# A change to a kernel

A Trainium2 kernel in raw Bass. Each change is traced through the code before it is run; then its result is given, and at the end why.

## The inputs

From the reference program:

~~~python
D_MODEL = 1024
BATCH = 1
SEQ = 256
DEPTH = 2
CHUNK = 64
Q_BLOCK = 128
N_MIXERS = 2
ATTN_HEADS = 8
ATTN_HEAD_DIM = D_MODEL // (2 * ATTN_HEADS)
ALIBI_MAX_BIAS = 8.0
MLSTM_INNER = 2 * D_MODEL
MLSTM_HEADS = 4
MLSTM_HEAD_DIM = MLSTM_INNER // MLSTM_HEADS
MLSTM_CONV = 4
QKV_BLOCK = 4
FFN_DENSE = ((8 * D_MODEL // 3 + 127) // 128) * 128
N_EXPERTS = 8
TOP_K = 2
FFN_EXPERT = 7 * D_MODEL // 2
N_ATTN_LAYERS = (DEPTH + 1) // 2
N_MLSTM_LAYERS = DEPTH // 2
NORM_EPS = 1e-6
kernel_name = 'hybrid_diffattn_mlstm_moe_trunk'
_drawn_inputs = setup_inputs
def setup_inputs(seed: int = 0) -> dict:
    key = jax.random.key(seed)
    ks = jax.random.split(key, 32)
    f32 = jnp.float32
    D, NA, NM = D_MODEL, N_ATTN_LAYERS, N_MLSTM_LAYERS
    DI, NH, DA = MLSTM_INNER, MLSTM_HEADS, ATTN_HEAD_DIM
    G = DI // QKV_BLOCK
    def nrm(k, shape, scale):
        return jax.random.normal(k, shape, f32) * scale
    b_gate = jnp.concatenate([nrm(ks[19], (NM, NH), 0.1),
                              jnp.linspace(3.0, 6.0, NH, dtype=f32)[None, :] + nrm(ks[20], (NM, NH), 0.1)], axis=-1)
    return {
        'x': nrm(ks[0], (BATCH, SEQ, D), 1.0),
        'c': nrm(ks[1], (BATCH, D), 1.0),
        'mod_w': nrm(ks[2], (DEPTH, D, 6 * D), D ** -0.5),
        'mod_b': nrm(ks[3], (DEPTH, 6 * D), 0.02),
        'norm_g': 1.0 + nrm(ks[4], (DEPTH, 4, D), 0.05),
        'attn_w_in': nrm(ks[5], (NA, D, 3 * D), D ** -0.5),
        'attn_w_out': nrm(ks[6], (NA, D, D), D ** -0.5),
        'attn_lambda': nrm(ks[7], (NA, 4, DA), 0.1),
        'attn_subln': 1.0 + nrm(ks[8], (NA, 2 * DA), 0.05),
        'ffn_w_gate': nrm(ks[9], (NA, D, FFN_DENSE), D ** -0.5),
        'ffn_w_up': nrm(ks[10], (NA, D, FFN_DENSE), D ** -0.5),
        'ffn_w_down': nrm(ks[11], (NA, FFN_DENSE, D), FFN_DENSE ** -0.5),
        'mlstm_w_in': nrm(ks[12], (NM, D, 2 * DI), D ** -0.5),
        'mlstm_conv_w': nrm(ks[13], (NM, MLSTM_CONV, DI), MLSTM_CONV ** -0.5),
        'mlstm_conv_b': nrm(ks[14], (NM, DI), 0.02),
        'mlstm_w_q': nrm(ks[15], (NM, G, QKV_BLOCK, QKV_BLOCK), QKV_BLOCK ** -0.5),
        'mlstm_w_k': nrm(ks[16], (NM, G, QKV_BLOCK, QKV_BLOCK), QKV_BLOCK ** -0.5),
        'mlstm_w_v': nrm(ks[17], (NM, G, QKV_BLOCK, QKV_BLOCK), QKV_BLOCK ** -0.5),
        'mlstm_w_gate': nrm(ks[18], (NM, 3 * DI, 2 * NH), (3 * DI) ** -0.5),
        'mlstm_b_gate': b_gate,
        'mlstm_skip': 1.0 + nrm(ks[21], (NM, DI), 0.05),
        'mlstm_norm': 1.0 + nrm(ks[22], (NM, DI), 0.05),
        'mlstm_w_out': nrm(ks[23], (NM, DI, D), DI ** -0.5),
        'moe_w_router': nrm(ks[24], (NM, D, N_EXPERTS), D ** -0.5),
        'moe_b_router': nrm(ks[25], (NM, N_EXPERTS), 0.01),
        'moe_w_gate': nrm(ks[26], (NM, N_EXPERTS, D, FFN_EXPERT), D ** -0.5),
        'moe_w_up': nrm(ks[27], (NM, N_EXPERTS, D, FFN_EXPERT), D ** -0.5),
        'moe_w_down': nrm(ks[28], (NM, N_EXPERTS, FFN_EXPERT, D), FFN_EXPERT ** -0.5),
    }
def setup_inputs(seed=0):
    import zlib
    import numpy as np
    out = dict(_drawn_inputs(seed))
    spreads = {}
    factors = {}
    for name, (base, spread) in spreads.items():
        noise = np.random.default_rng([zlib.crc32(name.encode()), seed]).standard_normal(out[name].shape)
        drawn = base * np.exp(spread * noise) if base else spread * noise
        out[name] = __import__('jax').numpy.asarray(drawn.astype(out[name].dtype))
    for name, factor in factors.items():
        out[name] = (out[name] * factor).astype(out[name].dtype)
    return out
~~~

## The kernel

This version passes the check below. Parts that the changes do not touch are left out, as marked.

~~~python
from contextlib import ExitStack
import concourse.bass as bass
from concourse import mybir
ALU = mybir.AluOpType
ACT = mybir.ActivationFunctionType
F32 = mybir.dt.float32
I32 = mybir.dt.int32
U32 = mybir.dt.uint32
AX_X = mybir.AxisListType.X
P = 128
D = 1024
KT = D // P
S = 256
TT = S // P
HEADS, HD, DA = 8, 128, 64
FF = ((8 * D // 3 + 127) // 128) * 128
FT = FF // P
INNER = 2 * D
IT = INNER // P
MH, MD = 4, 512
MK = MD // P
CONV = 4
E = 8
# ... lines 24 to 29 left out
SLOTS = 7
SLOT = 4096
WC = 512
DK = SLOT // D
UB = 4
def chunk_plan():
    up = lambda m, j, n=WC: (m, j * WC, n, "pe")
    mod = lambda layer, j: (f"mod{layer}", j * WC, WC, "dve")
    plan = [mod(0, j) for j in range(4)]
    after = {0: [4, 5], 1: [6], 2: [7, 8], 3: [9], 4: [10], 5: [11]}
    for j in range(6):
        plan += [up("attn_in", j)] + [mod(0, m) for m in after[j]]
    plan += [("attn_out", k, DK, "pe") for k in range(0, KT, DK)]
    for j in range(6):
        n = min(WC, FF - j * WC)
        plan += [up("gate", j, n), up("up", j, n), mod(1, 2 * j), mod(1, 2 * j + 1)]
    k = 0
    for n in [4, 4, 4, 4, 2, 2, 2]:
        plan.append(("down", k, n, "pe"))
        k += n
    plan += [up("mlstm_in", j) for j in range(8)]
    plan += [("mlstm_out", k, DK, "pe") for k in range(0, IT, DK)]
# ... lines 52 to 54 left out
EC = 3 * FE // WC
assert NPRE % SLOTS == 0 and EC % SLOTS == 0
PRE_USES = NPRE // SLOTS
FILLS = {}
FILLS["attn"] = 1 + KT // 2
# ... lines 60 to 67 stand in the diff
        self.n = start
    def next(self, k=1):
        self.n += k
        return self.n
def trunk(nc, a, out):
    with ExitStack() as ctx:
        def sb(name, shape, dt=F32):
            return ctx.enter_context(nc.sbuf_tensor(name, shape, dt))
        def sem(name):
            return ctx.enter_context(nc.semaphore(name))
        ring = sb("ring", [P, SLOTS, SLOT])
        x = sb("x", [P, TT, D])
        hT = sb("hT", [P, KT, S])
# ... lines 81 to 95 left out
        qkv_blocks = sb("qkv_blocks", [P, 3, IT, 4])
        w_gates = sb("w_gates", [P, 3 * IT, 2 * MH])
        b_gates = sb("b_gates", [P, 2 * MH])
        w_router = sb("w_router", [P, KT, E])
        b_router = sb("b_router", [P, E])
# ... lines 101 to 148 left out
        rows = area(3 * P, after_acc).rearrange("p (r n) -> p r n", r=3)
        qT = area(2048, after_acc + 3 * P).rearrange("p (k s) -> p k s", k=KT)
        kT = area(2048).rearrange("p (k s) -> p k s", k=KT)
# ... lines 152 to 155 left out
        oT = area(2048).rearrange("p (k s) -> p k s", k=KT)
        dist = area(384)
        lam_in = area(4 * DA).rearrange("p (i n) -> p i n", i=4)
        hid = area(FT * S, after_acc).rearrange("p (k s) -> p k s", k=FT)
        PAD = CONV - 1
        xm = area(IT * (S + PAD), 0).rearrange("p (k s) -> p k s", k=IT)
        xc = area(IT * S).rearrange("p (k s) -> p k s", k=IT)
        k_in = area(IT * S).rearrange("p (k s) -> p k s", k=IT)
        v_in = area(TT * INNER).rearrange("p (t d) -> p t d", t=TT)
        vT2 = area(2 * S).rearrange("p (b s) -> p b s", b=2)
        m_share = at[0]
# ... lines 167 to 173 stand in the diff
        hx = ye
        y_sum = area(TT * D).rearrange("p (t d) -> p t d", t=TT)
        scat = area(TT * S).rearrange("p (t s) -> p t s", t=TT)
# ... lines 177 to 179 left out
        ps = ctx.enter_context(nc.psum_tensor("ps", [P, 8, 512], F32))
        cA, cB, cC = 0, P, 2 * P
        conv_w = lambda j, t: vecs[:, cA + j * IT + t:cA + j * IT + t + 1]
# ... lines 183 to 185 left out
        c_cols = vecs[:, cB:cB + KT]
        norm_g = lambda layer, i: vecs[:, cB + 8 + (layer * 4 + i) * KT:cB + 8 + (layer * 4 + i + 1) * KT]
        subln = vecs[:, cB + 72:cB + 73]
        mod_b = vecs[:, cC:cC + 96].rearrange("p (l n) -> p l n", l=2)
# ... lines 190 to 195 stand in the diff
        freed = sem("freed")
        u_full = sem("u_full")
        u_free = sem("u_free")
# ... lines 199 to 221 left out
        silu_ready = sem("silu_ready")
# ... lines 223 to 227 left out
        logf_ln = sem("logf_ln")
        logf_ready = sem("logf_ready")
# ... lines 230 to 235 stand in the diff
        route = sem("route")
        counts_ready = sem("counts_ready")
        sel_ready = sem("sel_ready")
        scat_full = sem("scat_full")
        scat_ready = sem("scat_ready")
        ye_ready = sem("ye_ready")
# ... lines 242 to 247 stand in the diff
        def weights(matrix, first, n):
            if matrix.startswith("mod"):
                w = a["mod_w"][int(matrix[3])]
            else:
                w = {"attn_in": a["attn_w_in"], "attn_out": a["attn_w_out"], "gate": a["ffn_w_gate"],
                     "up": a["ffn_w_up"], "down": a["ffn_w_down"], "mlstm_in": a["mlstm_w_in"],
# ... lines 254 to 257 left out
        def slot_up(s, n=WC):
            return ring[:, s, 0:KT * n].rearrange("p (k n) -> p k n", n=n)
        def slot_down(s, k=DK):
            return ring[:, s, 0:k * D].rearrange("p (k n) -> p k n", n=D)
        order = {(m, f): i for i, (m, f, n, r) in enumerate(PLAN)}
        read_by = []
        n_mod = n_down = n_y = 0
        for m, f, n, r in PLAN:
            j = f // WC
            if r == "dve":
                n_mod += 1
                read_by.append((acc_ready, n_mod))
            elif m == "attn_in":
                read_by.append((u_full, FILLS["attn"] + 2 * (j + 1)))
# ... lines 272 to 278 stand in the diff
            else:
                n_down += 1
                read_by.append((pe_read, n_down))
        def wait_chunk(eng, i):
            eng.wait_ge(landed[i % SLOTS], 16 * (i // SLOTS + 1))
        def expert_chunk(sp, e, c):
            s = c % SLOTS
            n_up = 2 * (FE // WC)
            if c < n_up:
                w = a["moe_w_gate"] if c % 2 == 0 else a["moe_w_up"]
                src = w[0][e].rearrange("(k p) n -> p k n", p=P)[:, :, (c // 2) * WC:(c // 2 + 1) * WC]
                sp.dma_start(slot_up(s), src).then_inc(landed[s], 16)
            else:
                j = c - n_up
# ... lines 293 to 298 stand in the diff
                    sp.wait_ge(*read_by[i - SLOTS])
                dst = slot_down(i % SLOTS, n) if m in ("attn_out", "down", "mlstm_out") else slot_up(i % SLOTS, n)
                sp.dma_start(dst, weights(m, f, n)).then_inc(landed[i % SLOTS], 16)
            with sp.Fori(0, E) as e:
                for c in range(EC):
                    sp.wait_ge(freed, e * EC + (c + 1))
                    expert_chunk(sp, e, c)
            sp.wait_ge(x_new, 4)
            sp.dma_start(out[0].rearrange("(t p) d -> p t d", p=P), x[:]).then_inc(stored, 16)
            sp.wait_ge(stored, 16)
        def pool_program(pool):
            steps = Count()
# ... lines 311 to 323 stand in the diff
            pool.affine_select(out=tri[:], in_=tri[:], compare_op=ALU.is_ge, fill=0.0, base=0,
                               pattern=[[1, P]], channel_multiplier=-1)
# ... lines 326 to 337 left out
            pool.iota(dist[:, P:3 * P], pattern=[[1, S]], base=-P, channel_multiplier=-1,
                      allow_small_or_imprecise_dtypes=True).then_inc(consts, 1)
            def power(n, src, dst, width):
                pool.wait_ge(var_ready, n)
                pool.tensor_tensor(dst, src, exponent[:, 0:width], ALU.pow).then_inc(rstd_ready, 1)
            power(1, var, rstd, TT)
            power(2, var16, rstd16, TT * HEADS)
            for n in range(3, 7):
# ... lines 346 to 352 stand in the diff
                pool.tensor_tensor(
                    bd[:, t % 2].rearrange("p m (g o) -> p m g o", o=4),
                    qkv_blocks[:, :, t, :].unsqueeze(2).broadcast_to([P, 3, P // 4, 4]),
                    block4[:].unsqueeze(1).unsqueeze(3).broadcast_to([P, 3, P // 4, 4]),
                    ALU.mult).then_inc(bd_ready, 1)
            for h in range(MH):
# ... lines 359 to 361 left out
        def act_program(act):
            steps = Count()
# ... lines 364 to 386 stand in the diff
                else:
                    act.wait_ge(x_new, n)
# ... lines 389 to 391 left out
            def normed_x(n, powers):
                act.wait_ge(rstd_ready, powers)
                for t in range(TT):
                    ins = act.activation(xn[:, t], x[:, t], ACT.Copy, scale=rstd[:, t:t + 1])
                ins.then_inc(xn_ready, 1)
            def squares_y(n):
# ... lines 398 to 401 left out
                for i in range(4):
                    ins = act.activation(junk(i), ps[:, 4 + i], ACT.Square, accum_out=sq_sum[:, i:i + 1])
# ... lines 404 to 409 stand in the diff
            normed_x(0, 1)
            def exps(h):
# ... lines 412 to 419 left out
            def move_aT(h):
# ... lines 421 to 423 left out
                act.activation(aT[:, h % 2], ps[:, 4 + h % 2, 0:384], ACT.Copy).then_inc(aT_ready, 1)
            def move_o(h):
                act.wait_ge(o_full, h + 1)
                act.activation(o_nat[:, :, h * HD:(h + 1) * HD],
                               ps[:, 6 + h % 2, 0:S].rearrange("p (t d) -> p t d", t=TT), ACT.Copy).then_inc(o_ready, 1)
# ... lines 429 to 439 left out
            for ft in range(FT):
                act.wait_ge(u_full, u + ft + 1)
                act.activation(hid[:, ft, :], ps[:, (u + ft) % UB, 0:S], ACT.Silu).then_inc(silu_ready, 1)
# ... lines 443 to 445 left out
            for j in range(4):
                act.wait_ge(conv_ready, j + 1)
                for t in range(4 * j, 4 * j + 4):
                    ins = act.activation(xc[:, t], xc[:, t], ACT.Silu, bias=conv_b(t))
# ... lines 450 to 453 left out
            for h in range(MH):
                act.wait_ge(rmax_ready, h + 1)
                b = h % 2
# ... lines 457 to 468 stand in the diff
            act.wait_ge(route, 1)
            act.activation(rt[:, :, 3, 1], rt[:, :, 3, 0], ACT.Exp).then_inc(route, 1)
            act.wait_ge(counts_ready, 1)
            act.wait_ge(hx_ready, 2)
            act.nop().then_inc(silu_moe, 2)
            act.nop().then_inc(turn_free, 2)
# ... lines 475 to 499 stand in the diff
            act.wait_ge(y_added, 1 + E)
            for t in range(TT):
# ... lines 502 to 514 stand in the diff
                with eng.Else():
                    body(e, P // 2)
                eng.nop()
        def pe_program(pe):
            u = Count()
            reads = Count()
            def bank():
                n = u.next()
                if n > UB:
                    pe.wait_ge(u_free, n - UB)
                return ps[:, (n - 1) % UB]
            def chunk(m, f, n=WC):
# ... lines 527 to 529 left out
            def mod_sum(layer, j, n):
                pe.wait_ge(acc_ready, n + 1)
                dst = ps[:, 7 if (layer == 1 or j < 4) else 6]
# ... lines 533 to 539 left out
            def transposes(src):
                for i in range(KT // 2):
# ... lines 542 to 546 left out
                    ins.then_inc(u_full, 1)
            def broadcast_gate(diagonals):
                pe.wait_ge(diag_ready, diagonals)
                for i in range(2):
                    b = bank()
                    pe.matmul(b, ones[:], scratch[:, i * 512:(i + 1) * 512], start=True, stop=True).then_inc(u_full, 1)
# ... lines 553 to 571 left out
            pe.wait_ge(consts, 1)
            pe.wait_ge(rows_loaded, 16 * 8)
# ... lines 574 to 576 left out
            ins.then_inc(u_full, 1)
# ... lines 578 to 582 left out
            pe.wait_ge(u_free, u.n)
            after = {0: [4, 5], 1: [6], 2: [7, 8], 3: [9], 4: [10], 5: [11]}
            for j in range(6):
                i = chunk("attn_in", j * WC)
                w = slot_up(i % SLOTS)
                for g in range(2):
# ... lines 589 to 595 left out
                    ins.then_inc(u_full, 1)
# ... lines 597 to 603 left out
            pe.wait_ge(u_free, u.n)
            pe.wait_ge(t_free, 2)
            def scores(h):
                for c in range(2):
# ... lines 608 to 610 left out
                    pe.matmul(b[:, P:3 * P], qT[r, h, P:2 * P], kT[r, h, :], start=True, stop=True).then_inc(u_full, 1)
# ... lines 612 to 637 left out
            pe.wait_ge(u_free, u.n)
# ... lines 639 to 641 left out
            pe.wait_ge(u_free, u.n)
            assert u.n == FILLS["ffn"], u.n
            pe.wait_ge(t_free, 3)
            for j in range(6):
                n = min(WC, FF - j * WC)
                ig, iu = chunk("gate", j * WC), chunk("up", j * WC)
                wg, wu = slot_up(ig % SLOTS, n), slot_up(iu % SLOTS, n)
                for c in range(n // P):
# ... lines 650 to 652 left out
                    ins.then_inc(u_full, 1)
# ... lines 654 to 661 left out
            pe.wait_ge(u_free, u.n - 2)
            first = 0
            chunks = []
            for n in [4, 4, 4, 4, 2, 2, 2]:
                chunks.append((first, n))
# ... lines 667 to 669 left out
            pe.wait_ge(u_free, u.n)
            def mlstm_in(j):
                i = chunk("mlstm_in", j * WC)
                w = slot_up(i % SLOTS)
                for g in range(2):
                    b = bank()
                    for c in range(2):
                        ins = up_tile(b[:, c * S:(c + 1) * S], w, 2 * g + c)
                    ins.then_inc(u_full, 1)
            for j in range(4):
                mlstm_in(j)
# ... lines 681 to 687 stand in the diff
                    for m, src in enumerate((xm[:, t, PAD:PAD + S], k_in[:, t], vT2[:, t % 2])):
                        ins = pe.matmul(ps[:, 4 + tt, 0:2 * MH], src[:, r], w_gates[:, m * IT + t, :],
                                        start=(t == 0 and m == 0), stop=(t == IT - 1 and m == 2))
                ins.then_inc(gates_full, 1)
            for t in range(IT):
# ... lines 693 to 695 left out
                xt = xm[:, t, PAD:PAD + S]
# ... lines 697 to 699 left out
                pe.matmul(b[:, S + P:2 * S], xt[:, P:S], blocks[:, 2], start=True, stop=True).then_inc(u_full, 1)
                b = bank()
                pe.matmul(b[:, 0:S], blocks[:, 0], xc[:, t], start=True, stop=True)
                pe.matmul(b[:, S:2 * S], blocks[:, 1], xc[:, t], start=True, stop=True).then_inc(u_full, 1)
# ... lines 704 to 709 left out
            pe.matmul(ps[:, 6, MH:2 * MH], tri[:], logf[:, 1], start=False, stop=True).then_inc(cum_full, 1)
# ... lines 711 to 713 left out
            def m_scores(h):
# ... lines 715 to 721 left out
                ins.then_inc(u_full, 1)
            def m_values(h, scored):
                w, wT = head_weights(h)
                pe.wait_ge(u_free, scored)
# ... lines 726 to 728 left out
                ins.then_inc(u_full, 1)
                pe.wait_ge(u_free, u.n)
                c = slice(h * MD, (h + 1) * MD)
                pe.matmul(ps[:, 6], wT[:, 0:P], v_in[:, 0, c], start=True, stop=True)
                pe.matmul(ps[:, 7], wT[:, P:2 * P], v_in[:, 0, c], start=True, stop=False)
                pe.matmul(ps[:, 7], wT[:, 2 * P:3 * P], v_in[:, 1, c], start=False, stop=True).then_inc(num_full, 1)
            def m_turn(h):
                pe.wait_ge(hh_ready, h + 1)
                for g in range(2):
                    b = bank()
                    for c in range(2):
                        for t in range(TT):
                            k = MK * h + 2 * g + c
                            ins = pe.transpose(b[:, c * S + t * P:c * S + (t + 1) * P], v_in[:, t, k * P:(k + 1) * P], ident[:])
                    ins.then_inc(u_full, 1)
# ... lines 744 to 758 stand in the diff
            pe.wait_ge(t_free, 6)
            for t in range(TT):
                for k in range(KT):
                    ins = pe.matmul(ps[:, 4 + t, 0:E], hT[:, k, t * P:(t + 1) * P], w_router[:, k, :],
                                    start=(k == 0), stop=(k == KT - 1))
# ... lines 764 to 767 left out
            pe.matmul(b[:, 0:E], tri_strict[:], chosen(0), start=True, stop=True)
            pe.matmul(b[:, E:2 * E], ones[:], chosen(0), start=True, stop=False)
            pe.matmul(b[:, E:2 * E], tri_strict[:], chosen(1), start=False, stop=True)
            pe.matmul(b[:, 2 * E:3 * E], ones[:], chosen(0), start=True, stop=False)
            pe.matmul(b[:, 2 * E:3 * E], ones[:], chosen(1), start=False, stop=True).then_inc(logits_full, 1)
            broadcast_gate(6)
            assert u.n == FILLS["moe"], u.n
            def expert(e, width):
                tiles, sw = shape_of(width)
# ... lines 777 to 781 left out
                for st in range(tiles):
                    for t in range(TT):
                        ins = pe.transpose(ps[:, 4, st * S + t * P:st * S + (t + 1) * P],
                                           selw[:, t, st * P:(st + 1) * P], ident[:])
                ins.then_inc(scat_full, 1)
                for i in range(KT // 2):
# ... lines 788 to 794 left out
                def step(n):
                    j, st = n // tiles, n % tiles
                    arrived(2 * j)
                    arrived(2 * j + 1)
                    if n >= 2:
# ... lines 800 to 809 stand in the diff
                    pe.wait_ge(hx_ready, step_count(e, n, tiles))
                    if n >= 2:
                        pe.wait_ge(turn_free, step_count(e, n - 2, tiles))
                    elif n == 0:
                        pe.wait_ge(scat_ready, e + 1)
                    for c in range(4):
                        ins = pe.transpose(ps[:, 6 + n % 2, c * P:(c + 1) * P], hx[:, n % 2, c * P:(c + 1) * P], ident[:])
                        if c == 0 and chunks_read:
                            ins.then_inc(freed, chunks_read)
                    ins.then_inc(turn_full, 2 // tiles)
                for n in range(EJ * tiles + 1):
                    if n < EJ * tiles:
                        step(n)
                    if n:
                        last_tile = n < EJ * tiles and n % tiles == tiles - 1
                        turn(n - 1, (4 if tiles == 1 and n == 1 else 2) if last_tile else 0)
# ... lines 826 to 847 stand in the diff
            pe.nop().then_inc(turn_full, 2)
            pe.wait_ge(counts_ready, 1)
            with pe.Fori(0, E) as e:
                by_width(pe, e, expert)
        def dve_program(dve):
# ... lines 853 to 860 left out
            def full():
                n = u.next()
                dve.wait_ge(u_full, n)
                return ps[:, (n - 1) % UB]
# ... lines 865 to 878 left out
            def emptied(ins):
                return ins.then_inc(u_free, 1)
            def variance(src, n_sums, sq):
                dve.wait_ge(sq_ready, sq)
                if n_sums == 2:
                    link(dve.tensor_tensor(var, sq_sum[:, 0:4:2], sq_sum[:, 1:4:2], ALU.add))
                    src = var
                dve.tensor_scalar(var, src, 1.0 / D, EPS, ALU.mult, ALU.add).then_inc(var_ready, 1)
# ... lines 887 to 900 left out
            def gate_rows():
                for i in range(2):
                    emptied(dve.tensor_copy(gate_bc[:, i * 512:(i + 1) * 512], full()))
                dve.wait_ge(u_free, u.n)
# ... lines 905 to 916 left out
                dve.tensor_tensor(x[:, t], x[:, t], scratch, ALU.add).then_inc(x_new, 1)
                xs.next()
# ... lines 919 to 925 stand in the diff
            link(dve.scalar_tensor_tensor(out=dist, in0=dist, scalar=-1.0, in1=dist, op0=ALU.mult, op1=ALU.max))
            dve.memset(dist[0:CHUNK, CHUNK:P], BIG)
# ... lines 928 to 938 left out
            dve.tensor_tensor(modc[:, 0, 0:16], ps[:, 7, 0:16], mod_b[:, 0, 0:16], ALU.add).then_inc(t_free, 1)
            dve.wait_ge(t_free, 1)
            link(dve.scalar_tensor_tensor(out=mul_c[:, 0], in0=modc[:, 0, 8:16], scalar=1.0, in1=norm_g(0, 0),
# ... lines 942 to 960 left out
            dve.tensor_tensor(modc[:, 0, 16:48], ps[:, 6, 16:48], mod_b[:, 0, 16:48], ALU.add).then_inc(t_free, 1)
# ... lines 962 to 967 left out
            def logits(h):
# ... lines 969 to 975 left out
                dve.wait_ge(u_free, u.n)
# ... lines 977 to 1008 left out
            dve.tensor_tensor(o16, o16, rstd16.unsqueeze(2).broadcast_to([P, TT * HEADS, HD]), ALU.mult).then_inc(on_ready, 1)
# ... lines 1010 to 1016 left out
            for j in range(6):
                n = min(WC, FF - j * WC)
                for c in range(n // P):
                    ft = 4 * j + c
                    b = full()
                    dve.wait_ge(silu_ready, ft + 1)
# ... lines 1023 to 1029 left out
            dve.tensor_tensor(modc[:, 1], ps[:, 7, 0:48], mod_b[:, 1], ALU.add).then_inc(t_free, 1)
# ... lines 1031 to 1040 left out
            dve.wait_ge(consts, 2)
            for j in range(4):
                for g in range(2):
                    t0 = 4 * j + 2 * g
                    emptied(dve.tensor_copy(xm[:, t0:t0 + 2, PAD:PAD + S], full().rearrange("p (k s) -> p k s", k=2)))
                dve.wait_ge(u_free, u.n)
# ... lines 1047 to 1066 left out
            dve.wait_ge(gates_full, IT)
# ... lines 1068 to 1098 left out
            def weigh(h):
# ... lines 1100 to 1108 left out
                dve.wait_ge(u_free, u.n)
# ... lines 1110 to 1115 left out
            def outputs(h):
# ... lines 1117 to 1121 left out
                for t in range(TT):
                    ins = dve.bn_stats(bn6[:, t], v_in[:, t, c])
# ... lines 1124 to 1129 left out
                for t in range(TT):
                    ins = dve.tensor_scalar(v_in[:, t, c], v_in[:, t, c], mean_var[:, t, 0:1], rstd[:, t:t + 1],
                                            ALU.subtract, ALU.mult)
                ins.then_inc(hh_ready, 1)
            def turned_outputs(h):
                for g in range(2):
                    b = full()
                    for c in range(2):
                        t = MK * h + 2 * g + c
# ... lines 1139 to 1157 stand in the diff
            add_output(lambda t, c: ps[:, 4 + 2 * t + c])
            variance(sq_sum[:, 0:2], 1, 7)
# ... lines 1160 to 1163 left out
            for t in range(TT):
                ins = dve.tensor_tensor(logit[:, t], ps[:, 4 + t, 0:E], b_router[:], ALU.add)
# ... lines 1166 to 1192 left out
            dve.tensor_copy(counts[:], ps[:, 6, 2 * E:3 * E]).then_inc(counts_ready, 1)
            for t in range(TT):
                ins = dve.tensor_copy(per_e[:, :, t], ps[:, 6, t * E:(t + 1) * E])
# ... lines 1196 to 1199 left out
            dve.memset(ye, 0.0).then_inc(hx_ready, 2)
            dve.wait_ge(counts_ready, 1)
            assert u.n == FILLS["moe"], u.n
            def expert(e, width):
                tiles, sw = shape_of(width)
# ... lines 1205 to 1211 stand in the diff
                                            ALU.is_equal, ALU.mult)
                ins.then_inc(sel_ready, 1)
                for i in range(KT // 2):
                    dve.wait_ge(gather_full, e * (KT // 2) + (i + 1))
                    for j in range(2):
                        k = 2 * i + j
# ... lines 1218 to 1227 stand in the diff
                for t in range(TT):
                    for c in range(2):
                        r = slice(c * 512, (c + 1) * 512)
                        ins = dve.tensor_tensor(y_sum[:, t, r], y_sum[:, t, r], ps[:, 4 + 2 * t + c], ALU.add)
                ins.then_inc(y_added, 1)
            with dve.Fori(0, E) as e:
# ... lines 1234 to 1236 left out
        silu_moe = sem("silu_moe")
# ... lines 1238 to 1242 left out
        turn_free = sem("turn_free")
# ... lines 1244 to 1278 left out
~~~

## The check

Each version is built for the chip and then run in the instruction-level simulator with its race detector on. The run must end, and the outputs must be finite and agree with the reference within bounds. A version can fail by a data race, a semaphore race, a deadlock, NaN or inf, wrong values, a read of memory that it has not written, or a refusal by the build. The simulator fills memory that was never written with NaN and refuses most reads of bytes that still belong to an earlier tile.

## Change 1, to the kernel above

~~~diff
--- before.py
+++ after.py
@@ -60,8 +60,10 @@
 FILLS["ffn"] = FILLS["attn"] + 12 + 2 * HEADS + 2 + KT // 2 + KT // 2
 FILLS["x_m"] = FILLS["ffn"] + FT + 2 + KT // 2
 FILLS["qkv"] = FILLS["x_m"] + 8
-FILLS["z"] = FILLS["qkv"] + 2 * IT + 4 * MH
-FILLS["moe"] = FILLS["z"] + IT // 2 + 2 + KT // 2 + 2
+FILLS["cell"] = FILLS["qkv"] + 2 * IT
+FILLS["moe"] = FILLS["cell"] + 6 * MH + 2 + KT // 2 + 2
+def fills_after_z(h):
+    return FILLS["cell"] + (6 * h - 2 if h else 0) + 3
 EJ = FE // WC
 class Count:
     def __init__(self, start=0):
@@ -167,7 +169,6 @@
         bd = area(2 * 3 * P, m_share).rearrange("p (b m o) -> p b m o", b=2, m=3)
         dw = area(2 * 384, m_share).rearrange("p (b n) -> p b n", b=2)
         diag_m = area(512, m_share)
-        zs = v_in[:, 0, 0:1024].rearrange("p (b k s) -> p b k s", b=2, k=2)
         xg = area(KT * S, 2048).rearrange("p (k s) -> p k s", k=KT)
         eh = area(ET * S).rearrange("p (k s) -> p k s", k=ET)
         ye = area(TT * D).rearrange("p (t d) -> p t d", t=TT)
@@ -190,6 +191,8 @@
         consts = sem("consts")
         x_loaded = sem("x_loaded")
         rows_loaded = sem("rows_loaded")
+        rows_clear = sem("rows_clear")
+        lam_loaded = sem("lam_loaded")
         small_loaded = sem("small_loaded")
         landed = [sem(f"landed{s}") for s in range(SLOTS)]
         pe_read = sem("pe_read")
@@ -230,6 +233,7 @@
         cum_full = sem("cum_full")
         rmax_ready = sem("rmax_ready")
         dw_ready = sem("dw_ready")
+        m_out_ready = sem("m_out_ready")
         num_full = sem("num_full")
         hh_ready = sem("hh_ready")
         logits_full = sem("logits_full")
@@ -242,6 +246,8 @@
         spread = sem("spread")
         y_added = sem("y_added")
         stored = sem("stored")
+        def z_in(h):
+            return xm[:, MK * h:MK * (h + 1), PAD:PAD + S]
         def head_weights(h):
             k = k_in[:, MK * h:MK * (h + 1), :].rearrange("p k s -> p (k s)")
             return k[:, 0:384], k[:, 384:768]
@@ -272,7 +278,7 @@
             elif m in ("gate", "up"):
                 read_by.append((u_full, FILLS["ffn"] + min(4 * (j + 1), FT)))
             elif m == "mlstm_in":
-                read_by.append((u_full, (FILLS["x_m"] if j < 4 else FILLS["z"]) + 2 * (j % 4 + 1)))
+                read_by.append((u_full, FILLS["x_m"] + 2 * (j + 1) if j < 4 else fills_after_z(j - 4)))
             elif f + n == {"attn_out": KT, "down": FT, "mlstm_out": IT}[m]:
                 n_y += 1
                 read_by.append((y_full, n_y))
@@ -293,6 +299,16 @@
                 src = a["moe_w_down"][0][e].rearrange("(k p) n -> p k n", p=P)[:, j * DK:(j + 1) * DK, :]
                 sp.dma_start(slot_down(s), src).then_inc(landed[s], 16)
         def sp_program(sp):
+            sp.wait_ge(rows_clear, 1)
+            cw = a["mlstm_conv_w"][0]
+            sp.dma_start(rows[0:64, 0, :], cw.rearrange("j (t p) -> (j t) p", p=P)).then_inc(rows_loaded, 16)
+            sp.dma_start(rows[64:80, 0, :], a["mlstm_conv_b"][0].rearrange("(t p) -> t p", p=P)).then_inc(rows_loaded, 16)
+            sp.dma_start(rows[80:96, 0, :], a["mlstm_skip"][0].rearrange("(t p) -> t p", p=P)).then_inc(rows_loaded, 16)
+            sp.dma_start(rows[96:112, 0, :], a["mlstm_norm"][0].rearrange("(t p) -> t p", p=P)).then_inc(rows_loaded, 16)
+            sp.dma_start(rows[0:8, 1, :], a["c"][0].rearrange("(t p) -> t p", p=P)).then_inc(rows_loaded, 16)
+            sp.dma_start(rows[8:72, 1, :], a["norm_g"].rearrange("l i (t p) -> (l i t) p", p=P)).then_inc(rows_loaded, 16)
+            sp.dma_start(rows[72:73, 1, :], a["attn_subln"]).then_inc(rows_loaded, 16)
+            sp.dma_start(rows[0:96, 2, :], a["mod_b"].rearrange("l (t p) -> (l t) p", p=P)).then_inc(rows_loaded, 16)
             sp.dma_start(x[:], a["x"][0].rearrange("(t p) d -> p t d", p=P)).then_inc(x_loaded, 16)
             for i, (m, f, n, r) in enumerate(PLAN):
                 if i >= SLOTS:
@@ -311,13 +327,13 @@
             def link(ins):
                 ins.then_inc(pstep, 1)
                 pool.wait_ge(pstep, steps.next())
+            pool.memset(rows, 0.0).then_inc(rows_clear, 1)
             pool.memset(exponent, -0.5)
             pool.memset(ones[:], 1.0)
             pool.memset(ident[:], 0.0)
             pool.memset(tri[:], 1.0)
             pool.memset(tri_strict[:], 1.0)
             pool.memset(causal[:], 0.0)
-            pool.memset(rows, 0.0)
             link(pool.memset(block4[:], 1.0))
             pool.affine_select(out=ident[:], in_=ident[:], compare_op=ALU.not_equal, fill=1.0, base=0,
                                pattern=[[-1, P]], channel_multiplier=1)
@@ -346,7 +362,7 @@
                 power(n, var, rstd, TT)
             pool.wait_ge(u_free, FILLS["x_m"])
             pool.memset(xm[:, :, 0:PAD], 0.0).then_inc(consts, 1)
-            pool.wait_ge(small_loaded, 16 * 8)
+            pool.wait_ge(small_loaded, 16 * 7)
             for t in range(IT):
                 if t >= 2:
                     pool.wait_ge(gates_full, t - 1)
@@ -364,23 +380,7 @@
             def link(ins):
                 ins.then_inc(astep, 1)
                 act.wait_ge(astep, steps.next())
-            act.dma_start(lam_in[:], a["attn_lambda"][0].unsqueeze(0).broadcast_to([P, 4, DA])).then_inc(small_loaded, 16)
-            act.wait_ge(consts, 1)
-            cw = a["mlstm_conv_w"][0]
-            act.dma_start(rows[0:64, 0, :], cw.rearrange("j (t p) -> (j t) p", p=P)).then_inc(rows_loaded, 16)
-            act.dma_start(rows[64:80, 0, :], a["mlstm_conv_b"][0].rearrange("(t p) -> t p", p=P)).then_inc(rows_loaded, 16)
-            act.dma_start(rows[80:96, 0, :], a["mlstm_skip"][0].rearrange("(t p) -> t p", p=P)).then_inc(rows_loaded, 16)
-            act.dma_start(rows[96:112, 0, :], a["mlstm_norm"][0].rearrange("(t p) -> t p", p=P)).then_inc(rows_loaded, 16)
-            act.dma_start(rows[0:8, 1, :], a["c"][0].rearrange("(t p) -> t p", p=P)).then_inc(rows_loaded, 16)
-            act.dma_start(rows[8:72, 1, :], a["norm_g"].rearrange("l i (t p) -> (l i t) p", p=P)).then_inc(rows_loaded, 16)
-            act.dma_start(rows[72:73, 1, :], a["attn_subln"]).then_inc(rows_loaded, 16)
-            act.dma_start(rows[0:96, 2, :], a["mod_b"].rearrange("l (t p) -> (l t) p", p=P)).then_inc(rows_loaded, 16)
-            for m, name in enumerate(("mlstm_w_q", "mlstm_w_k", "mlstm_w_v")):
-                act.dma_start(qkv_blocks[:, m], a[name][0].rearrange("(t g) i o -> (g i) t o", g=P // 4)).then_inc(small_loaded, 16)
-            act.dma_start(w_gates[:], a["mlstm_w_gate"][0].rearrange("(k p) n -> p k n", p=P)).then_inc(small_loaded, 16)
-            act.dma_start(b_gates[:], a["mlstm_b_gate"].broadcast_to([P, 2 * MH])).then_inc(small_loaded, 16)
-            act.dma_start(w_router[:], a["moe_w_router"][0].rearrange("(k p) n -> p k n", p=P)).then_inc(small_loaded, 16)
-            act.dma_start(b_router[:], a["moe_b_router"].broadcast_to([P, E])).then_inc(small_loaded, 16)
+            act.dma_start(lam_in[:], a["attn_lambda"][0].unsqueeze(0).broadcast_to([P, 4, DA])).then_inc(lam_loaded, 16)
             def squares_x(n):
                 if n == 0:
                     act.wait_ge(x_loaded, 16)
@@ -404,6 +404,12 @@
                 ins.then_inc(sq_ready, 1)
             act.wait_ge(u_free, 1)
             act.activation(cond[:], c_cols, ACT.Silu).then_inc(cond_ready, 1)
+            for m, name in enumerate(("mlstm_w_q", "mlstm_w_k", "mlstm_w_v")):
+                act.dma_start(qkv_blocks[:, m], a[name][0].rearrange("(t g) i o -> (g i) t o", g=P // 4)).then_inc(small_loaded, 16)
+            act.dma_start(w_gates[:], a["mlstm_w_gate"][0].rearrange("(k p) n -> p k n", p=P)).then_inc(small_loaded, 16)
+            act.dma_start(b_gates[:], a["mlstm_b_gate"].broadcast_to([P, 2 * MH])).then_inc(small_loaded, 16)
+            act.dma_start(w_router[:], a["moe_w_router"][0].rearrange("(k p) n -> p k n", p=P)).then_inc(small_loaded, 16)
+            act.dma_start(b_router[:], a["moe_b_router"].broadcast_to([P, E])).then_inc(small_loaded, 16)
             act.wait_ge(lam_ready, 1)
             act.activation(lam_e, lam_s, ACT.Exp).then_inc(lam_ready, 1)
             squares_x(0)
@@ -457,12 +463,8 @@
                 act.activation(e_m, m_sum, ACT.Exp, scale=-1.0)
                 act.activation(dw[:, b, 0:P], dw[:, b, 0:P], ACT.Exp, bias=neg_m[:, 0:1])
                 act.activation(dw[:, b, P:3 * P], dw[:, b, P:3 * P], ACT.Exp, bias=neg_m[:, 1:2]).then_inc(dw_ready, 1)
-            u = FILLS["z"]
-            for i in range(IT // 2):
-                act.wait_ge(u_full, u + i + 1)
-                if i >= 2:
-                    act.wait_ge(u_free, u + i - 1)
-                act.activation(zs[:, i % 2].rearrange("p k s -> p (k s)"), ps[:, (u + i) % UB], ACT.Silu).then_inc(silu_ready, 1)
+                act.wait_ge(u_free, fills_after_z(h))
+                act.activation(z_in(h), z_in(h), ACT.Silu).then_inc(silu_ready, 1)
             squares_y(3)
             squares_x(3)
             normed_x(3, 12)
@@ -475,25 +477,28 @@
             def expert(e, width):
                 tiles, sw = shape_of(width)
                 act.wait_ge(scat_full, e + 1)
-                act.activation(scat[0:sw, 0:tiles, :],
-                               ps[0:sw, 4, 0:tiles * S].rearrange("p (t s) -> p t s", t=tiles), ACT.Copy).then_inc(scat_ready, 1)
+                act.activation(scat[:, 0:tiles, :],
+                               ps[:, 4, 0:tiles * S].rearrange("p (t s) -> p t s", t=tiles), ACT.Copy).then_inc(scat_ready, 1)
                 for n in range(EJ * tiles + 1):
                     if n < EJ * tiles:
                         act.wait_ge(step_full, step_count(e, n, tiles))
                         if n >= 2:
                             act.wait_ge(turn_full, step_count(e, n - 2, tiles))
-                        act.activation(hx[0:sw, n % 2, 0:WC], ps[0:sw, 2 * (n % 2)], ACT.Silu).then_inc(silu_moe, 2 // tiles)
+                        r = slice(0, sw[n % tiles])
+                        act.activation(hx[r, n % 2, 0:WC], ps[r, 2 * (n % 2)], ACT.Silu).then_inc(silu_moe, 2 // tiles)
                     if n:
                         m = n - 1
                         act.wait_ge(turn_full, step_count(e, m, tiles))
-                        act.activation(eh[:, 4 * (m // tiles):4 * (m // tiles) + 4, (m % tiles) * P:(m % tiles) * P + sw],
-                                       ps[:, 6 + m % 2].rearrange("p (c s) -> p c s", c=4)[:, :, 0:sw],
+                        j, st = m // tiles, m % tiles
+                        act.activation(eh[:, 4 * j:4 * j + 4, st * P:st * P + sw[st]],
+                                       ps[:, 6 + m % 2].rearrange("p (c s) -> p c s", c=4)[:, :, 0:sw[st]],
                                        ACT.Copy).then_inc(turn_free, 2 // tiles)
                 act.wait_ge(freed, e * EC + (SLOTS + EC))
                 for st in range(tiles):
                     for n in range(2):
-                        src = ps[P // 2:P, 5] if width < P and n else ps[0:sw, 4 + 2 * st + n]
-                        ins = act.activation(ye[0:sw, st, n * 512:(n + 1) * 512], src, ACT.Copy)
+                        r = second_half(sw[st]) if n else slice(0, sw[st])
+                        src = ps[r, 4 + 2 * st + n]
+                        ins = act.activation(ye[0:sw[st], st, n * 512:(n + 1) * 512], src, ACT.Copy)
                 ins.then_inc(ye_ready, 1)
             with act.Fori(0, E) as e:
                 by_width(act, e, expert)
@@ -502,13 +507,19 @@
                 ins = act.activation(xn[:, t], y_sum[:, t], ACT.Square, accum_out=sq_sum[:, t:t + 1])
             ins.then_inc(sq_ready, 1)
         def shape_of(width):
-            return (width + P - 1) // P, min(width, P)
+            return (width + P - 1) // P, [min(width - t, P) for t in range(0, width, P)]
+        def second_half(sw):
+            return slice(P // 2, P) if sw < P else slice(0, P)
         def step_count(e, n, tiles):
             return e * (2 * EJ) + (2 + (n + 1) * (2 // tiles))
         def by_width(eng, e, body):
             n = eng.value_load(counts[0:1, bass.ds(e, 1)], min_val=0, max_val=S)
             with eng.If(n > P):
-                body(e, S)
+                with eng.If(n > P + P // 2):
+                    body(e, S)
+                with eng.Else():
+                    body(e, P + P // 2)
+                eng.nop()
             with eng.Else():
                 with eng.If(n > P // 2):
                     body(e, P)
@@ -681,7 +692,7 @@
             def gate_products(t):
                 pe.wait_ge(u_free, FILLS["qkv"] + 2 * (t + 1))
                 if t == 0:
-                    pe.wait_ge(small_loaded, 16 * 8)
+                    pe.wait_ge(small_loaded, 16 * 7)
                     pe.wait_ge(t_free, 5)
                 for tt in range(TT):
                     r = slice(tt * P, (tt + 1) * P)
@@ -744,15 +755,13 @@
             for h in range(MH):
                 m_scores(h)
                 scored = u.n
+                mlstm_in(4 + h)
                 if h:
                     m_turn(h - 1)
                 m_values(h, scored)
             m_turn(MH - 1)
-            assert u.n == FILLS["z"], u.n
-            for j in range(4, 8):
-                mlstm_in(j)
             broadcast_gate(5)
-            pe.wait_ge(u_free, u.n - 2)
+            pe.wait_ge(m_out_ready, MH)
             project("mlstm_out", [(k, DK) for k in range(0, IT, DK)], xc, 5)
             transposes_x(3)
             pe.wait_ge(u_free, u.n)
@@ -800,10 +809,10 @@
                         pe.wait_ge(hx_ready, step_count(e, n - 2, tiles))
                     wg, wu = slot_up((2 * j) % SLOTS), slot_up((2 * j + 1) % SLOTS)
                     b = 2 * (n % 2)
-                    low = slice(P // 2, P) if width < P else slice(0, P)
+                    low = second_half(sw[st])
                     for k in range(KT):
-                        x_k = xg[:, k, st * P:st * P + sw]
-                        pe.matmul(ps[0:sw, b], x_k, wg[:, k, :], start=(k == 0), stop=(k == KT - 1))
+                        x_k = xg[:, k, st * P:st * P + sw[st]]
+                        pe.matmul(ps[0:sw[st], b], x_k, wg[:, k, :], start=(k == 0), stop=(k == KT - 1))
                         ins = pe.matmul(ps[low, b + 1], x_k, wu[:, k, :], start=(k == 0), stop=(k == KT - 1))
                     ins.then_inc(step_full, 2 // tiles)
                 def turn(n, chunks_read):
@@ -826,22 +835,22 @@
                 for j in range(ET // DK):
                     c = 2 * EJ + j
                     arrived(c)
-                    pe.wait_ge(turn_free, step_count(e, EJ * tiles - 1, tiles) if j == 0 else step_count(e, EJ * tiles - 1, tiles))
+                    pe.wait_ge(turn_free, step_count(e, EJ * tiles - 1, tiles))
                     w = slot_down(c % SLOTS)
-                    for k in range(DK):
-                        ft = DK * j + k
-                        for st in range(tiles):
+                    for st in range(tiles):
+                        for k in range(DK):
+                            ft = DK * j + k
                             for n in range(2):
-                                dst = ps[P // 2:P, 5] if width < P and n else ps[0:sw, 4 + 2 * st + n]
-                                ins = pe.matmul(dst, eh[:, ft, st * P:st * P + sw],
+                                r = second_half(sw[st]) if n else slice(0, sw[st])
+                                ins = pe.matmul(ps[r, 4 + 2 * st + n], eh[:, ft, st * P:st * P + sw[st]],
                                                 w[:, k, n * 512:(n + 1) * 512], start=(ft == 0), stop=(ft == ET - 1))
                     ins.then_inc(freed, 1)
                 pe.wait_ge(ye_ready, e + 1)
                 for t in range(TT):
                     for n in range(2):
                         for st in range(tiles):
-                            ins = pe.matmul(ps[:, 4 + 2 * t + n], scat[0:sw, st, t * P:(t + 1) * P],
-                                            ye[0:sw, st, n * 512:(n + 1) * 512], start=(st == 0), stop=(st == tiles - 1))
+                            ins = pe.matmul(ps[:, 4 + 2 * t + n], scat[0:sw[st], st, t * P:(t + 1) * P],
+                                            ye[0:sw[st], st, n * 512:(n + 1) * 512], start=(st == 0), stop=(st == tiles - 1))
                 ins.then_inc(spread, 1)
             pe.wait_ge(u_free, u.n)
             pe.nop().then_inc(step_full, 2)
@@ -919,7 +928,7 @@
             b = full()
             emptied(dve.tensor_copy(vecs[:], b[:, 0:3 * P]))
             dve.wait_ge(u_free, 1)
-            dve.wait_ge(small_loaded, 16 * 8)
+            dve.wait_ge(lam_loaded, 16)
             link(dve.tensor_tensor(lam_in[:, 0:4:2], lam_in[:, 0:4:2], lam_in[:, 1:4:2], ALU.mult))
             dve.tensor_reduce(lam_s, lam_in[:, 0:4:2], AX_X, ALU.add).then_inc(lam_ready, 1)
             dve.wait_ge(consts, 1)
@@ -1139,19 +1148,21 @@
                         ins = dve.scalar_tensor_tensor(out=xc[:, t], in0=b[:, c * S:(c + 1) * S], scalar=norm_m(t),
                                                        in1=xc[:, t], op0=ALU.mult, op1=ALU.add)
                     emptied(ins)
+                dve.wait_ge(u_free, u.n)
+                dve.wait_ge(silu_ready, FT + h + 1)
+                dve.tensor_tensor(xc[:, MK * h:MK * (h + 1)], xc[:, MK * h:MK * (h + 1)], z_in(h), ALU.mult)\
+                    .then_inc(m_out_ready, 1)
             for h in range(MH):
                 exponents(h)
                 weigh(h)
+                for g in range(2):
+                    t0 = MK * h + 2 * g
+                    emptied(dve.tensor_copy(xm[:, t0:t0 + 2, PAD:PAD + S], full().rearrange("p (k s) -> p k s", k=2)))
                 if h:
                     turned_outputs(h - 1)
                 turned_weights(h)
                 outputs(h)
             turned_outputs(MH - 1)
-            dve.wait_ge(u_free, u.n)
-            for i in range(IT // 2):
-                b = full()
-                dve.wait_ge(silu_ready, FT + i + 1)
-                emptied(dve.tensor_tensor(xc[:, 2 * i:2 * i + 2], xc[:, 2 * i:2 * i + 2], zs[:, i % 2], ALU.mult))
             gate_diagonals(2)
             gate_rows()
             variance(None, 2, 6)
@@ -1205,7 +1216,7 @@
                 dve.tensor_copy(cur[:], per_e[:, bass.ds(e, 1), :].rearrange("p a n -> p (a n)")).then_inc(cur_ready, 1)
                 dve.wait_ge(cur_ready, e + 1)
                 for t in range(TT):
-                    n = max(width, P)
+                    n = tiles * P
                     dve.tensor_scalar(sel[:, t, 0:n], slot_iota[:, 0:n], cur[:, t:t + 1], cur[:, 2 + t:3 + t],
                                       ALU.is_equal, ALU.mult)
                     ins = dve.tensor_scalar(selw[:, t, 0:n], slot_iota[:, 0:n], cur[:, t:t + 1], cur[:, 4 + t:5 + t],
@@ -1218,10 +1229,10 @@
                         ins = dve.tensor_scalar(xg[:, k, 0:width], ps[:, i, j * S:j * S + width], mul_c[:, 3, k:k + 1],
                                                 modc[:, 1, 24 + k:25 + k], ALU.mult, ALU.add)
                 ins.then_inc(xg_ready, 1)
-                up = slice(P // 2, P) if width < P else slice(0, P)
                 for n in range(EJ * tiles):
+                    r, up = slice(0, sw[n % tiles]), second_half(sw[n % tiles])
                     dve.wait_ge(silu_moe, step_count(e, n, tiles))
-                    dve.tensor_tensor(hx[0:sw, n % 2, 0:WC], hx[0:sw, n % 2, 0:WC], ps[up, 2 * (n % 2) + 1],
+                    dve.tensor_tensor(hx[r, n % 2, 0:WC], hx[r, n % 2, 0:WC], ps[up, 2 * (n % 2) + 1],
                                       ALU.mult).then_inc(hx_ready, 2 // tiles)
                 dve.wait_ge(y_added, e + 1)
                 dve.wait_ge(spread, e + 1)
~~~

### Trace

1. The diff, in order.
- FILLS: `"z"` becomes `"cell"`, plus `fills_after_z(h)`. Counts on `u_full` and `u_free`.
- `zs`, a view of `v_in`, goes. `z_in(h)`, a view of `xm`, arrives.
- Semaphores `rows_clear`, `lam_loaded`, `m_out_ready` are new.
- `read_by` for `mlstm_in` chunks 4 to 7.
- SP: the eight `rows` DMAs come here, behind `rows_clear`.
- Pool: memset of `rows` goes first; `small_loaded` drops to 16 * 7.
- ACT: `lam_in` gets its own semaphore, seven small DMAs move after `cond`, the `consts` wait goes.
- ACT: the z Silu is in place, per head.
- ACT, DVE, PE experts: `sw` is a list and width 192 is added.
- `by_width` nests another If.
- PE: `mlstm_in(4 + h)` in the head loop, wait on `m_out_ready`, down loop reordered.
- DVE: z copies, product per head, wait on `lam_loaded`.

2. Fill counts. Let C = FILLS["cell"]. Head 0: `m_scores` C+1, `mlstm_in(4)` C+2 and C+3, `m_values` C+4. Head 1: scores C+5, z C+6 and C+7, `m_turn(0)` C+8 and C+9, weights C+10. Head 3: scores C+17, z C+18 and C+19, turn C+21, weights C+22, and `m_turn(3)` C+24. `fills_after_z` gives C+3, C+4+3 = C+7, C+13 and C+19, which match. The MoE total is C+24+2+4+2; the old one was C+16+8+2+4+2, the same.

3. Do the DVE drains match? DVE runs `weigh(h)` (scores), two z copies, `turned_outputs(h-1)` (two), then `turned_weights(h)`. That is PE's order. Banks for head 1's z are C+6 and C+7 and need `u_free` at C+2 and C+3, which head 0's z copies give. `scored = u.n` is taken before `mlstm_in`, so `pe.wait_ge(u_free, scored)` still names the scores' drain.

4. Does z overwrite anything live in `xm`? The gate products enumerate `(xm[:, t, PAD:PAD + S], k_in[:, t], vT2[:, t % 2])` against the three parts of `w_gates`, so by then `xm` appears to hold q. The lines of `m_scores` are left out, but it would read q of head h. The z copy for head h writes tiles 4h to 4h+3 only, after `full()` has seen that head's first z fill (C+2 for head 0), a fill later than the scores of that head. The Trainium skill states that MATMULs complete in program order, so the scores' reads have ended. Later heads' q lies in other tiles. The gate products ended at `dve.wait_ge(gates_full, IT)`, before the first copy. No overwrite is found.

5. Is the z chain ordered across engines? ACT waits `u_free` at `fills_after_z(h)`, which includes both copies, then runs Silu in place and increments `silu_ready`. The base is FT, from the `hid` loop, so head h gives FT+h+1. DVE waits for exactly that, and also `u_free, u.n` for its own `xc` writes, which covers the same-engine read after write that the VectorE page of the Trainium skill warns about. The product increments `m_out_ready`, and PE waits for MH = 4 before `project`. All of `xc` is then final.

6. Is there a cycle? ACT head h: `rmax_ready`, exponentials, `dw_ready`, `u_free` at C+3 for head 0, Silu. DVE needs `dw_ready` for `weigh(0)`, then drains z, needing only PE's `mlstm_in(4)`. That needs its chunk and `hT`. The next writer of `hT`, `gate_diagonals(2)`, comes later, on DVE after all four heads. DVE's wait for Silu(0) is inside head 1, after `weigh(1)`; ACT passed Silu(0) before the exponentials of head 1. For head 3, Silu waits C+19, which DVE drains before `turned_outputs(2)`. `broadcast_gate(5)` waits for `gate_diagonals(2)`, which DVE reaches after all four products, without needing PE's projection. No cycle.

7. Ring slots. Chunk j of `mlstm_in` with j = 4 is last read by the fill C+3, j = 7 by C+19; SP waits C+3 before reusing the slot of j = 4, and the slots of j = 5 to 7 are reused by expert chunks behind `freed`. Those `u_full` increments come from PE's last tile of each chunk. Safe.

8. Startup. Pool's memset of `rows` increments `rows_clear`; SP waits 1 and issues conv_w, conv_b, skip, norm, c, norm_g, subln and mod_b, eight DMAs on disjoint rows, and PE waits `16 * 8` in full. ACT lost `consts`, but its first compute shown follows `act.wait_ge(u_free, 1)`, reached only after PE's `consts` wait and DVE's copy. `rows` lies at `after_acc`, and `x` is a separate buffer.

9. Small loads: three blocks, `w_gates`, `b_gates`, `w_router`, `b_router` are seven. Pool and PE wait 112. DVE formerly waited for all at the start and now only for `lam_in`. Could DVE read `b_gates` early? It reads after `gates_full`, and PE waited 112 before its first gate product. `b_router` is read with the router's logits, later on the same chain. `lam_in` is covered by `lam_loaded` 16.

10. Width 192: tiles = 2, sw = [128, 64]. DVE writes `sel` and `selw` for `tiles * P` = 256 columns, so both selw transposes read written bytes. For width 64 n is 128, hence all 128 partitions of bank 4 are written and the full-height copy into `scat` reads nothing unwritten. The gather matmuls are left out; DVE reads `width` columns per k from them.

11. Step n = 1, st = 1: x_k is columns 128:192, gate goes to ps[0:64, 2], up to ps[64:128, 3]. ACT reads rows 0:64 of bank 2, DVE rows 64:128 of bank 3 with one SBUF input. The transpose then reads `hx[:, 1]` with partitions 64:128 stale. Are they written and ordered? The initial `dve.memset(ye, 0.0)` covers them, and a former expert's `ye` write is ordered by `ye_ready`, waited for by PE. The values are finite, and only columns 0:64 go on to `eh[..., 128:192]`. Closed.

12. Down products: st = 1 uses ps[0:64, 6] and ps[64:128, 7]; st = 0 uses banks 4 and 5. With st outside k, each bank still sees ft = 0 first and ft = ET-1 last, one group per bank, so the zero-region rule of the Trainium skill's PSUM page is kept. Banks 6 and 7 were drained, by `turn_free` of the last step. ACT's copy picks the same halves. The spread contracts 128 rows and then 64 rows, `scat[0:64, 1]` with `ye[0:64, 1]`, slots 128 to 191.

13. Branches: n > 192 runs 256, 129 to 192 runs 192, 65 to 128 runs 128, else 64. Each body with two tiles adds 1 per step over 14 steps, one tile adds 2 over 7. Chunk releases are 7 * 2 = 14, or 4 + 5 * 2 = 14. All engines read the same `counts`, so they take the same branch.

14. Weighing. No fault follows from the printed lines. The riskiest new access is the z copy over q in `xm`, closed by `full()` on a fill after the scores and by the per-head tiles. Residual risk sits in left-out lines that might use `sw` as a number or alias `xm`. The forecast is a pass.

Verdict before the run: it passes the check (chance of passing: 87 in 100).

### Result

The version passed the check.

## Why change 1 passed

A near version deadlocked:

~~~text
DeadlockException: Deadlock detected!
simulate(): machine quiescent with 70 timeline(s) still parked — deadlock:
  core 0 I-2587: parked on SemWait { wait: SyncWait { sync_type: semaphore, id: 116, ant_name: Some("u_free"), wait_mode: sem_ge_imm, wait_value: Some(121), wait_reg: None }, receive_overhead_ns: 29 }
  core 0 I-402: parked on SemWait { wait: SyncWait { sync_type: semaphore, id: 125, ant_name: Some("var_ready"), wait_mode: sem_ge_imm, wait_value: Some(8), wait_reg: None }, receive_overhead_ns: 35 }
[cut]
~~~

From that version to this one:

~~~diff
--- before.py
+++ after.py
@@ -464,5 +464,4 @@
                 act.activation(dw[:, b, 0:P], dw[:, b, 0:P], ACT.Exp, bias=neg_m[:, 0:1])
                 act.activation(dw[:, b, P:3 * P], dw[:, b, P:3 * P], ACT.Exp, bias=neg_m[:, 1:2]).then_inc(dw_ready, 1)
-            for h in range(MH):
                 act.wait_ge(u_free, fills_after_z(h))
                 act.activation(z_in(h), z_in(h), ACT.Silu).then_inc(silu_ready, 1)
~~~

The easiest place to break is the position of z's Silu in ACT's order. DVE in `turned_outputs(0)`, called in head 1, waits `dve.wait_ge(silu_ready, FT + h + 1)`, 22 + 1 = 23. ACT must issue that Silu before it waits for anything DVE produces later. Here `act.wait_ge(u_free, fills_after_z(h))` and the Silu stand in the same head loop as the exponentials, so Silu(0) follows head 0's `dw_ready` and needs only DVE's z copies of head 0.

The near version has a second `for h in range(MH):`, so all four heads' exponentials precede Silu(0). ACT then needs `act.wait_ge(rmax_ready, h + 1)` for head 2, while DVE stands in head 1 waiting for Silu(0): a cycle.

The message fits. FILLS["cell"] is 111, so `u_free` 121 is C+10, head 1's weights fill; PE likely stands at `pe.wait_ge(u_free, u.n)` in `m_values(1)`. DVE had emptied up to C+9 = 120. The `var_ready` 8 wait is likely Pool's for head 1, which `outputs(1)` never reached. The printed part names neither ACT's nor DVE's wait. The rule is the code's own: each engine runs its program in order, and a cycle of waits never ends.

On a chip. No chip run of this version is shown, and a pass in the simulator leaves that open.

The trace in hindsight. The forecast was right. Step 6 decided it: "ACT passed Silu(0) before the exponentials of head 1" is what the near version breaks. Step 14 ranked the z copy over q as riskiest instead; the near version's failure was the Silu order, already closed in step 6.

Step 10 is false in "both selw transposes": with `tiles` 2 and TT 2 the loop issues four.

Steps 4, 9 and 10 rested on left-out lines: q's place in `xm`, the reader of `b_gates`, the gather. The result settles those for the simulator's input; whether that input took the width 192 branch is not shown. The counts of steps 2, 7 and 13 recompute.

To carry over. When work of one engine moves into a per-head loop and another engine waits for it in the next head, check that it is issued before the first engine waits for anything that the other engine produces after that wait; matching totals do not show this.
